# Per-half pair loads and a reordered second-half turn in the up projection, with an earlier first tile in one mixer product's row additions

A Trainium2 kernel in raw Bass, reviewed for correctness before it was run.

## The reference

~~~python
import math
import jax, jax.numpy as jnp
from jax import lax
import numpy as np
D_MODEL = 1024
BATCH = 1
SEQ = 2048
DEPTH = 1
CHUNK = 64
N_META = 16
N_MIXERS = 3
POOL_WINDOWS = (2, 4, 8, 16)
N_POOL_GROUPS = len(POOL_WINDOWS)
POOL_GROUP = D_MODEL // N_POOL_GROUPS
N_HEADS = 8
HEAD_DIM = D_MODEL // N_HEADS
KV_LATENT = D_MODEL // 4
IDX_HEADS = 8
IDX_DIM = 64
TOPK_MAX = 256
Q_BLOCK = 128
CONV_WIDTH = 3
D_FF = -(-8 * D_MODEL // (3 * 256)) * 256
B_PROJ = D_MODEL + KV_LATENT + IDX_HEADS * IDX_DIM + IDX_DIM + IDX_HEADS
ALPHA = (2.0 * DEPTH) ** 0.25
BETA = (8.0 * DEPTH) ** -0.25
LN_EPS = 1e-5
kernel_name = "hybrid_pool_dsa_shortconv_deepnorm_trunk"
def _n_of_kind(kind):
    return (DEPTH - kind + N_MIXERS - 1) // N_MIXERS
def _chunk_ids(t):
    pos = jnp.arange(t)
    return jnp.where(pos < N_META, 0, 1 + (pos - N_META) // CHUNK)
def layer_norm(x, g, b):
    xf = x.astype(jnp.float32)
    mu = jnp.mean(xf, axis=-1, keepdims=True)
    var = jnp.mean(jnp.square(xf - mu), axis=-1, keepdims=True)
    y = (xf - mu) * lax.rsqrt(var + LN_EPS) * g.astype(jnp.float32) + b.astype(jnp.float32)
    return y.astype(x.dtype)
def swiglu_ffn(x, w_gu, w_down):
    gate, up = jnp.split(x @ w_gu, 2, axis=-1)
    return (jax.nn.silu(gate) * up) @ w_down
def pool_mixer(x, w_in, w_group, scale, w_out):
    b, t, _ = x.shape
    u = (x @ w_in).reshape(b, t, N_POOL_GROUPS, POOL_GROUP)
    cs = jnp.cumsum(u.astype(jnp.float32), axis=1)
    cs = jnp.pad(cs, ((0, 0), (1, 0), (0, 0), (0, 0)))
    hi = jnp.arange(t) + 1
    pooled = []
    for g, w in enumerate(POOL_WINDOWS):
        lo = jnp.maximum(hi - w, 0)
        win = cs[:, hi, g] - cs[:, lo, g]
        pooled.append(win / (hi - lo).astype(jnp.float32)[None, :, None])
    pooled = jnp.stack(pooled, axis=2).astype(x.dtype)
    y = jnp.einsum('btgc,gce->btge', pooled - u, w_group).reshape(b, t, D_MODEL)
    return (y * scale) @ w_out
def short_conv_mixer(x, w_in, conv_w, w_out):
    t = x.shape[1]
    bg, cg, hv = jnp.split(x @ w_in, 3, axis=-1)
    z = jnp.pad(cg * hv, ((0, 0), (CONV_WIDTH - 1, 0), (0, 0)))
    conv = sum(z[:, k:k + t] * conv_w[k] for k in range(CONV_WIDTH))
    return (bg * conv) @ w_out
def dsa_mixer(x, n_keys, w_in, w_uk, w_uv, w_out):
    b, t, _ = x.shape
    topk = min(TOPK_MAX, n_keys // 4)
    proj = x @ w_in
    o = 0
    q = proj[..., o:o + D_MODEL].reshape(b, t, N_HEADS, HEAD_DIM); o += D_MODEL
    c_kv = proj[..., o:o + KV_LATENT]; o += KV_LATENT
    q_idx = proj[..., o:o + IDX_HEADS * IDX_DIM].reshape(b, t, IDX_HEADS, IDX_DIM); o += IDX_HEADS * IDX_DIM
    k_idx = proj[..., o:o + IDX_DIM].astype(jnp.float32); o += IDX_DIM
    w_idx = proj[..., o:o + IDX_HEADS]
    nblk = -(-t // Q_BLOCK)
    tp = nblk * Q_BLOCK
    cid_all = _chunk_ids(tp)
    cid_k = cid_all[:t]
    def to_blocks(a):
        a = jnp.pad(a, [(0, 0), (0, tp - t)] + [(0, 0)] * (a.ndim - 2))
        return jnp.moveaxis(a.reshape(b, nblk, Q_BLOCK, *a.shape[2:]), 1, 0)
    def attend_block(args):
        qb, qib, wib, cq = args
        s = jnp.einsum('bqhd,bsd->bqhs', qib.astype(jnp.float32), k_idx)
        score = jnp.einsum('bqhs,bqh->bqs', jax.nn.relu(s), wib.astype(jnp.float32))
        allowed = cid_k[None, :] <= cq[:, None]
        score = jnp.where(allowed[None], score, -jnp.inf)
        top_val, top_idx = lax.top_k(score, topk)
        valid = top_val > -jnp.inf
        kv_sel = jax.vmap(lambda c, i: c[i])(c_kv, top_idx)
        q_lat = jnp.einsum('bqhd,hdl->bqhl', qb, w_uk)
        logits = jnp.einsum('bqhl,bqkl->bqhk', q_lat, kv_sel).astype(jnp.float32)
        logits = jnp.where(valid[:, :, None, :], logits * (HEAD_DIM ** -0.5), -jnp.inf)
        p = jax.nn.softmax(logits, axis=-1).astype(kv_sel.dtype)
        return jnp.einsum('bqhk,bqkl->bqhl', p, kv_sel)
    ctx = lax.map(attend_block, (to_blocks(q), to_blocks(q_idx), to_blocks(w_idx),
                                 cid_all.reshape(nblk, Q_BLOCK)))
    ctx = jnp.moveaxis(ctx, 0, 1).reshape(b, tp, N_HEADS, KV_LATENT)[:, :t]
    out = jnp.einsum('bthl,hld->bthd', ctx, w_uv).reshape(b, t, D_MODEL)
    return out @ w_out
def setup_inputs(seed: int = 0) -> dict:
    key = jax.random.key(seed)
    ks = iter(jax.random.split(key, 32))
    n_a, n_b, n_c = _n_of_kind(0), _n_of_kind(1), _n_of_kind(2)
    def nrm(shape, scale):
        return jax.random.normal(next(ks), shape, jnp.float32) * scale
    def near_one(shape):
        return 1.0 + nrm(shape, 0.02)
    d = D_MODEL
    return {
        "x": nrm((BATCH, SEQ, d), 1.0),
        "meta": nrm((N_META, d), 1.0),
        "a_w_in": nrm((n_a, d, d), d ** -0.5),
        "a_w_group": nrm((n_a, N_POOL_GROUPS, POOL_GROUP, POOL_GROUP), POOL_GROUP ** -0.5),
        "a_scale": near_one((n_a, d)),
        "a_w_out": nrm((n_a, d, d), BETA * d ** -0.5),
        "b_w_in": nrm((n_b, d, B_PROJ), d ** -0.5),
        "b_w_uk": nrm((n_b, N_HEADS, HEAD_DIM, KV_LATENT), HEAD_DIM ** -0.5),
        "b_w_uv": nrm((n_b, N_HEADS, KV_LATENT, HEAD_DIM), KV_LATENT ** -0.5),
        "b_w_out": nrm((n_b, d, d), BETA * d ** -0.5),
        "c_w_in": nrm((n_c, d, 3 * d), d ** -0.5),
        "c_conv": nrm((n_c, CONV_WIDTH, d), CONV_WIDTH ** -0.5),
        "c_w_out": nrm((n_c, d, d), BETA * d ** -0.5),
        "ln_mix_g": near_one((DEPTH, d)),
        "ln_mix_b": nrm((DEPTH, d), 0.02),
        "ffn_w_gu": nrm((DEPTH, d, 2 * D_FF), d ** -0.5),
        "ffn_w_down": nrm((DEPTH, D_FF, d), BETA * D_FF ** -0.5),
        "ln_ffn_g": near_one((DEPTH, d)),
        "ln_ffn_b": nrm((DEPTH, d), 0.02),
    }
def reference(x, meta, a_w_in, a_w_group, a_scale, a_w_out, b_w_in, b_w_uk, b_w_uv,
              b_w_out, c_w_in, c_conv, c_w_out, ln_mix_g, ln_mix_b, ffn_w_gu,
              ffn_w_down, ln_ffn_g, ln_ffn_b):
    b, seq, d = x.shape
    h = jnp.concatenate([jnp.broadcast_to(meta[None].astype(x.dtype), (b, N_META, d)), x], axis=1)
    for i in range(DEPTH):
        kind, j = i % N_MIXERS, i // N_MIXERS
        if kind == 0:
            m = pool_mixer(h, a_w_in[j], a_w_group[j], a_scale[j], a_w_out[j])
        elif kind == 1:
            m = dsa_mixer(h, seq, b_w_in[j], b_w_uk[j], b_w_uv[j], b_w_out[j])
        else:
            m = short_conv_mixer(h, c_w_in[j], c_conv[j], c_w_out[j])
        h = layer_norm(ALPHA * h + m, ln_mix_g[i], ln_mix_b[i])
        h = layer_norm(ALPHA * h + swiglu_ffn(h, ffn_w_gu[i], ffn_w_down[i]), ln_ffn_g[i], ln_ffn_b[i])
    return h[:, N_META:]
_drawn_inputs = setup_inputs
def setup_inputs(seed=0):
    import zlib
    import numpy as np
    out = dict(_drawn_inputs(seed))
    spreads = {}
    factors = {'meta': 8.0, 'a_scale': 6.832, 'ln_mix_b': 2.743, 'ln_ffn_g': 2.882, 'ln_ffn_b': 2.903}
    for name, (base, spread) in spreads.items():
        noise = np.random.default_rng([zlib.crc32(name.encode()), seed]).standard_normal(out[name].shape)
        drawn = base * np.exp(spread * noise) if base else spread * noise
        out[name] = __import__('jax').numpy.asarray(drawn.astype(out[name].dtype))
    for name, factor in factors.items():
        out[name] = (out[name] * factor).astype(out[name].dtype)
    return out
~~~

## The kernel before

This version passed the check below.

Parts that the change does not touch are left out, as marked.

~~~python
import functools
import math
from contextlib import ExitStack
import concourse.bass as bass
from concourse import mybir
F32 = mybir.dt.float32
F32R = mybir.dt.float32r
ALU = mybir.AluOpType
ACT = mybir.ActivationFunctionType
P = 128
TOK = 512
CW = 256
WINDOWS = (2, 4, 8, 16)
GROUPS = len(WINDOWS)
EPS = 1e-5
ALPHA = 2.0 ** 0.25
LO_AT = 32
H = max(WINDOWS)
KB = 1024
NP = 7
def trunk(nc, x, x_t, meta_t, w_in, first_t, second_t, w_group_t, w_out, mix_g, mix_b, w_gu, w_down, ffn_g, ffn_b,
          out, fold_dram, h_dram, hf_dram, af_dram, wt_dram, a22_dram, ft_dram):
    SEQ, D = x.shape
    N_META = meta_t.shape[2]
    JF = w_gu.shape[0]
    KT = D // P
    BLOCKS = SEQ // TOK
    TT = TOK // P
    PAIRS = D // CW
    HALVES = D // TOK
    KC = KT // 2
    MIXC = KT // KC
    CHUNK = KT * CW
# ... lines 34 to 36 left out
    UNITS = 4 * JF
    HALF_UNITS = 2 * JF
    MT = SEQ // 2 // P
    HALF_CHUNKS = 2 * PAIRS + NP
# ... lines 41 to 44 left out
    ADDS = HALVES * TT
    Q = 32
    QT = P // Q
    assert QT == 4 and D // QT == KT * Q
    x_rows = x.rearrange("(n p) d -> p n d", p=P)
    h_rows = h_dram.rearrange("(n p) d -> p n d", p=P)
    out_rows = out.rearrange("(n p) d -> p n d", p=P)
    with ExitStack() as ctx:
        def sb(name, shape, dt=F32):
            return ctx.enter_context(nc.sbuf_tensor(name, shape, dt))
        def sem(name):
            return ctx.enter_context(nc.semaphore(name))
# ... lines 57 to 86 left out
        ss_mix = at("ss_mix", R0 + 96 * KB, [P, 4, KC, P])
        nat_gu = at("nat_gu", N0, [P, 2, QT, D // QT])
        st_gu = at("st_gu", Z0, [P, 4, KC, P])
        ss_gu = at("ss_gu", Z0 + 8 * KB, [P, 4, KC, P])
        FA_AT = (32, 48, 64, 80, 96, 0, 16)
# ... lines 92 to 110 left out
        DA_AT = (X0, X0 + 11 * KB, R0 + 128 * KB)
# ... lines 112 to 122 left out
        shift = sb("shift", [P, TT])
        stats = sb("stats", [P, 2 * MT, HALVES, 6])
        mv = sb("mv", [P, 2 * MT, 2])
        var_eps = sb("var_eps", [P, 2 * MT])
        rstd = sb("rstd", [P, 2 * MT])
        minus_half = sb("minus_half", [P, TT])
        acc = ctx.enter_context(nc.psum_tensor("acc", [P, 6, TOK], F32))
        turn = ctx.enter_context(nc.psum_tensor("turn", [P, 2, TOK], F32))
        raw_landed = [sem("raw_landed0"), sem("raw_landed1")]
        wout_landed = [[sem(f"wout_landed{n}{e}") for e in range(2)] for n in range(2)]
        nat_landed = [sem("nat_landed0"), sem("nat_landed1")]
        x_late_landed = [sem("x_late_landed0"), sem("x_late_landed1")]
        z_landed = [[sem(f"z_landed{e}{j}") for j in range(TT)] for e in range(2)]
        first_landed = sem("first_landed")
        group2_landed = sem("group2_landed")
        meta_landed = sem("meta_landed")
        gb_landed = sem("gb_landed")
        fold_stored = [sem("fold_stored0"), sem("fold_stored1")]
        rows_stored = [[sem(f"rows_stored{e}{j}") for j in range(TT)] for e in range(2)]
        ft_landed = sem("ft_landed")
        ft_stored = sem("ft_stored")
        tf_landed = [sem("tf_landed0"), sem("tf_landed1")]
        tf_stored = [sem("tf_stored0"), sem("tf_stored1")]
        pair_landed = sem("pair_landed")
        st_stored = [sem("st_stored0"), sem("st_stored1")]
        ss_stored = sem("ss_stored")
        a22_stored = sem("a22_stored")
        a22_landed = sem("a22_landed")
        fs_landed = [sem(f"fs_landed{n}") for n in range(3)]
        wr_landed = [sem("wr_landed0"), sem("wr_landed1")]
        a_stored = [sem("a_stored0"), sem("a_stored1"), sem("a_stored2")]
        g_first_stored = sem("g_first_stored")
        sa_landed = sem("sa_landed")
        s_stored = sem("s_stored")
        dwr_landed = [sem("dwr_landed0"), sem("dwr_landed1")]
        dar_landed = [sem("dar_landed0"), sem("dar_landed1")]
        hz_landed = [sem(f"hz_landed{m}") for m in range(MT)]
        hs_landed = [sem("hs_landed0"), sem("hs_landed1")]
        mix_gb_kept = sem("mix_gb_kept")
        mgb_landed = sem("mgb_landed")
        row_landed = [sem(f"row_landed{n}") for n in range(len(rows))]
        row_final = sem("row_final")
        out_stored = sem("out_stored")
        ident_zero = sem("ident_zero")
        ident_ready = sem("ident_ready")
        half_ready = sem("half_ready")
        group_hi_ready = sem("group_hi_ready")
# ... lines 170 to 212 left out
        tf_made = [sem("tf_made0"), sem("tf_made1")]
        turn_done = sem("turn_done")
        turn_taken = sem("turn_taken")
        ss_made = sem("ss_made")
# ... lines 217 to 243 left out
        FINE = 2
        WOUT_PIECES = [[(e, slice(n * TOK, (n + 1) * TOK)) for e in range(2) for n in range(HALVES)] for _ in range(FINE)]
# ... lines 246 to 248 left out
        GROUP_PIECE = [slice(0, TOK), slice(TOK, 2 * TOK), slice(2 * TOK, GROUPS * TOK)]
        GROUP_TILES = [slice(0, 1), slice(1, 2), slice(2, GROUPS)]
# ... lines 251 to 271 left out
        LAST = BLOCKS - 1
        LAST_HALF = LAST // 2
        MIX_END = c_mix(LAST_HALF, NP - 1) + 1
        def mov_of(b):
            return mov[b in (1, 2)]
        LAST_ROWS = (2, 3, 0, 1)
# ... lines 278 to 280 left out
        FORM_D = (d11, d12, d11, d21, d12, e3, d22)
        FORM_SUMS = (0, 0, 6, 5, 7, 2, 0)
        FORM_GROUPS = (2, 4, 0, 0, 0, 0, 8)
        A_BANK = (acc[:, 4, :], acc[:, 5, :], turn[:, 0, :], turn[:, 1, :])
        B_BANK = tuple(acc[:, m, :] for m in range(TT))
        def mix_weights(t):
            return (fold_dram[0], fold_dram[1], ft_dram[1], ft_dram[0], fold_dram[3], ft_dram[2], ft_dram[3])[t]
        ADDED = (0, 0, TT, TT, 3 * TT, 4 * TT, 5 * TT, 6 * TT)
        HALF_ADDS = ADDED[NP]
        ALL_ADDS = 2 * HALF_ADDS
        def added_by(h, t, m):
            return h * HALF_ADDS + ADDED[t] + (2 if t == 3 else 1) * (m + 1)
        def form_ready(eng, h, t):
            if FORM_SUMS[t]:
                eng.wait_ge(sd_made, 7 * h + FORM_SUMS[t])
            else:
                eng.wait_ge(d_ready, 2 * PAIRS * h + FORM_GROUPS[t])
        def out_is_done(eng, h, t, m):
            if m < TT - 1:
                eng.wait_ge(out_done, (NP * h + t) * (TT - 1) + m + 1)
            else:
                eng.wait_ge(chunk_done, c_mix(h, t) + 1)
        def bank(n, which):
            return acc[:, 3 * (n % 2) + which, :]
        bank_d = turn[:, 0, :]
        def st_of(pi):
            return st_mix[pi % 2] if pi < 4 else st_gu
        def pair_rows(pi, a, kk):
            return zm[a][:, pi].rearrange("p (r c) -> p c r", c=KT)[:, kk]
        def turned_block(n):
            a, kh = ((1, 0), (0, 0), (0, 1), (1, 1))[n]
            src = nat_gu[:, a].rearrange("p g (r c) -> p g c r", c=KT)[:, :, kh * KC:(kh + 1) * KC]
            return st_gu[:, n].rearrange("p k (g t) -> p g k t", t=Q), src
        HF_OF = (0, 3, 4, 1, 5, 6, 2)
        def form_of(q):
            return (0, q) if q < NP else (1, (q - NP - 1) % NP)
        def form_place(q):
            half, i = form_of(q)
            return fa[1][0] if q == NP else fa[half][i]
        FS_SLOT = (1, 2, 1, 2, 1, 2, 1, 0, 1, 0, 1, 0, 1, 0)
        def fs_uses(q):
            return FS_SLOT[:q].count(FS_SLOT[q])
        def fs_holder(q):
            return max((r for r in range(q) if FS_SLOT[r] == FS_SLOT[q]), default=None)
        def ss_of(pi):
            return ss_mix if pi < 4 else ss_gu
        def w_source(n, i):
            r = wr[:, n % 2]
            return (r[:, 1], wt[:, 0], wt[:, 1], r[:, 0], r[:, 2], r[:, 3], wt[:, 2])[i]
        W_MADE = (0, 1, 3, 0, 2, 0, 4)
        TURN0 = 5
        FORM_HI = {(0, 3): NP - 1, (HALF_UNITS - 4, 3): NP, (HALF_UNITS - 2, 3): NP + 1}
        FORM_HI.update({(HALF_UNITS - 1, place): NP + q for place, q in ((1, 2), (3, 3), (5, 4), (6, 5))})
        FORM_LO = dict(FORM_HI)
        FORM_LO[0, 4] = FORM_LO.pop((0, 3))
        FORM_HI.update({(HALF_UNITS, 2): NP + 6})
        FORM_LO.update({(HALF_UNITS, 3): NP + 6})
        TF_STEPS = 2 * JF
        TF_UNITS = (tuple(range(3, HALF_UNITS - 2)), (5, 6, 9, 12, 15))
        TF_STEP = [{n: v for v, n in enumerate(units)} for units in TF_UNITS]
        TF_COUNT = [len(units) for units in TF_UNITS]
# ... lines 342 to 347 left out
        def pair_forms(pi):
            return hf_dram[pi // TT].rearrange("f j p n -> j p f n")[pi % TT]
        def turned_in(n):
            step, at_ = (n - TURN0) // 3, (n - TURN0) % 3
            return (TT + step, 2 * at_) if n >= TURN0 and step < TT and at_ < 2 else (None, None)
        ROW_UNIT0 = HALF_UNITS + 2
        assert ROW_UNIT0 + 2 * MT <= UNITS - 4
        TAKES = (1, 1, 1, 1, 1, 2, 1)
# ... lines 356 to 359 left out
        DP = (0, 2, 4, 6, 8, 10)
        DSTEPS = NP * MT
        LATE = 5
        UP_LAST = UNITS - 1
        @block.sync
        def _(sp):
            def load_chunk(c, slot, src):
                if c == c_in(0, 1):
                    sp.wait_ge(wout_lo_ready, wout_before(GROUPS))
                elif c > c_in(0, 1):
                    sp.wait_ge(w_lo_ready, after_fold(c - 2))
                for t in (2, 3, 5, 6):
                    if c == c_mix(0, t):
                        sp.wait_ge(ft_stored, 16 * KC)
                src = src.rearrange("p a b -> p (a b)")
                sp.dma_start(raw_of(c, slot)[:, 0:src.shape[1]], src).then_inc(raw_landed[slot], 16)
            def load_wout(grp):
                if grp == 0:
# ... lines 378 to 391 left out
            def load_z(b, j):
                e = b % 2
                if b >= 2:
                    sp.wait_ge(rows_stored[e][j], 16)
                    sp.wait_ge(turn_done, TT * (j + 1))
                elif not e:
                    sp.wait_ge(group_lo_ready, 3)
# ... lines 399 to 415 left out
            def store_fold(grp):
                sp.wait_ge(fold_a_staged, grp + 1)
                sp.wait_ge(fold_b_staged, grp + 1)
                for ct in range(2):
                    k = 2 * (GROUPS - 1 - grp) + ct
                    dst = fold_dram.rearrange("(n c) p k t -> c k p n t", n=HALVES)[k // KC, k % KC]
                    src = fold_st[:, grp, ct, :].rearrange("p (n t) -> p n t", n=HALVES)
                    sp.dma_start(dst, src).then_inc(fold_stored[grp % 2], 16)
            def load_group2():
                sp.dma_start(group_sb[:, GROUP_PIECE[2]], w_group_t).then_inc(group2_landed, 16)
            def w_down_cols(w, step):
                half = slice(step % 2 * (TOK // 2), (step % 2 + 1) * (TOK // 2))
                return w[:, :, step // 2, half].rearrange("b p n -> p b n")
            def load_tform(e, v):
                if v:
                    sp.wait_ge(tf_made[e], 4 * v)
                elif e == 0:
                    for j in LAST_ROWS[0:2]:
                        sp.wait_ge(rows_stored[1][j], 2 * 16)
                else:
                    sp.wait_ge(fa_lo, NP)
                sp.dma_start(dt_raw[e][:], w_down_cols(w_down, e * TF_COUNT[0] + v)).then_inc(tf_landed[e], 16)
            def store_tform(e, v):
                sp.wait_ge(tf_made[e], 4 * (v + 1))
                sp.dma_start(w_down_cols(wt_dram, e * TF_COUNT[0] + v), dt_t[e][:]).then_inc(tf_stored[e], 16)
            def load_pair(pi):
                half, j = pi // TT, pi % TT
                if pi == TT:
                    sp.wait_ge(fa_lo, NP)
                    for e in range(2):
                        for row in range(TT):
                            sp.wait_ge(rows_stored[e][row], 2 * 16)
                else:
                    sp.wait_ge(turn_done, TT * pi)
                src = h_dram.rearrange("(h a j g t) (q c) -> h j a g q t c", h=2, a=2, j=TT, g=QT, q=QT)[half, j]
                for a in range(2):
                    for n in range(QT):
                        sp.dma_start(nat_gu[:, a, n], src[a, n]).then_inc(pair_landed, 16)
            def load_form(q):
                half, i = form_of(q)
                if q % NP == 0:
                    for n in range(2):
                        sp.wait_ge(st_stored[n], 16 * TT // 2 * (half + 1))
                    sp.wait_ge(ss_stored, 16 * TT * (half + 1))
                if FS_SLOT[q] == 1 and q >= NP:
                    sp.wait_ge(tf_stored[1], 16 * TF_COUNT[1])
                if fs_holder(q) is not None:
                    sp.wait_ge(fa_lo, fs_holder(q) + 1)
                elif q < 2:
                    sp.wait_ge(d_ready, BLOCKS * PAIRS)
                sp.dma_start(fs[FS_SLOT[q]].rearrange("p j k t -> p j (k t)"),
                             hf_dram[half, HF_OF[i]].rearrange("j p n -> p j n")).then_inc(fs_landed[FS_SLOT[q]], 16)
            def store_a22():
                sp.wait_ge(fa_lo, NP + 1)
                sp.dma_start(a22_dram, f32(fa[1][0]).rearrange("p s j k t -> p (s j k t)")).then_inc(a22_stored, 16)
            def load_a22():
                sp.wait_ge(a22_stored, 16)
                sp.wait_ge(prod_done, NP * (HALF_UNITS - 1) + NP - 1)
                sp.dma_start(f32(fa[1][NP - 1]).rearrange("p s j k t -> p (s j k t)"), a22_dram).then_inc(a22_landed, 16)
            def load_unit(n):
                if n == 0:
# ... lines 477 to 494 left out
            def store_s(j):
                sp.wait_ge(s_made, 4 * j + 4)
                for t, src in ((3, sx[:, 0]), (5, sx[:, 1]), (2, sa[:, 0]), (4, sa[:, 1])):
                    sp.dma_start(af_dram[t, :, :, j, :].rearrange("m p t -> p m t"),
                                 src.rearrange("p h t -> p (h t)").rearrange("p (m t) -> p m t", t=P)
                                 ).then_inc(s_stored, 16)
            def load_dw(t, q):
# ... lines 502 to 508 left out
                if blk is None:
                    tforms_stored(sp)
                src = w_down[blk] if blk is not None else wt_dram[{2: 2, 3: 0, 5: 1, 6: 3}[t]]
                sp.dma_start(dwr[:, w % 2, 0:n, :], src[:, DP[q]:DP[q] + n, :]).then_inc(dwr_landed[w % 2], 16)
            def load_da(k):
                if k >= 2:
# ... lines 515 to 645 left out
                store_h(2, j)
            for n in range(UNITS):
                half, jj = n // HALF_UNITS, n // 2
                if n == HALF_UNITS:
                    load_form(NP + 6)
                if n + 2 < UNITS:
                    load_unit(n + 2)
                if n == HALF_UNITS:
                    load_a22()
                if n % 2 == 0 and jj - 1 >= JF:
                    store_s(jj - 1 - JF)
                if n in (3, 4):
                    for j in LAST_ROWS[2 * (n - 3):2 * (n - 2)]:
                        store_h(LAST, j)
                for e in range(2):
                    if n - 1 in TF_STEP[e]:
                        store_tform(e, TF_STEP[e][n - 1])
                if n == TURN0 - 1:
                    sp.wait_ge(a_stored[1], 16 * (n // 2))
                for e in range(2):
                    if n in TF_STEP[e]:
                        load_tform(e, TF_STEP[e][n])
                if turned_in(n + 1)[1] == 0:
                    load_pair(turned_in(n + 1)[0])
                if n == TURN0 + 3 * TT:
                    load_form(NP)
                    load_form(NP + 1)
                if n == HALF_UNITS - 3:
                    store_a22()
                    load_form(NP + 2)
                if n == HALF_UNITS - 1:
                    load_form(NP + 3)
                    load_form(NP + 4)
                    load_form(NP + 5)
                if half and n % 2 == 1:
                    load_sa(jj - JF)
                if n == ROW_UNIT0 - 1:
                    load_mgb()
                if 0 <= n - ROW_UNIT0 + 1 < 2 * MT:
                    load_row(n - ROW_UNIT0 + 1)
                if 0 <= n - ROW_UNIT0 < 2 * MT:
                    store_row(n - ROW_UNIT0)
                if n == UP_LAST - 3:
                    sp.wait_ge(row_final, 16 * 2 * MT)
                    load_dw(0, 0)
                    load_dw(0, 1)
                    load_da(0)
# ... lines 693 to 736 left out
        def _(pool):
# ... lines 738 to 843 left out
            for n in range(UNITS):
                half, jj = n // HALF_UNITS, n // 2
                if n % 2 == 0 and jj - 1 >= JF:
                    s_forms(jj - 1 - JF)
                if turned_in(n - 1)[1] == 2:
                    pair_sums(turned_in(n - 1)[0])
                if n + 2 < UNITS:
                    unit_t123(n + 2)
# ... lines 852 to 874 left out
        def _(pe):
            PARTS = ((0, 1), (0, 0), (1, 0))
            def chunk_is_split(c):
                pe.wait_ge(w_lo_ready, after_fold(c))
            def turn_part(pi, k):
# ... lines 880 to 884 left out
                for n, (a, kk) in enumerate(((1, k), (0, k), (0, KC + k), (1, KC + k))):
                    mm = nc.tensor.transpose(turn[:, k % 2, n * P:(n + 1) * P], pair_rows(pi, a, kk), ident[:])
                mm.then_inc(turn_done, 1)
            def hidden(c, x_of, slot, banks, before=None, between=None):
                chunk_is_split(c)
# ... lines 890 to 1010 left out
            def product(n, i):
                half = n // HALF_UNITS
                pe.wait_ge(wf_lo, NP * n + i + 1)
                if n == 0:
# ... lines 1015 to 1036 left out
                if i == 6:
                    pe.wait_ge(c22_made, n + 1)
                dst = (bank(n, 0), bank_d, bank(n, 1), bank(n, 0), bank(n, 1), bank(n, 2), bank(n, 1))[i]
                slot = (NP * n + i) % 8
                for k in range(KC):
                    for n3, (a, v) in enumerate(PARTS):
                        mm = nc.tensor.matmul(dst, wf[:, slot, a, k, :], fa[half][i][:, v, :, k, :],
                                              start=i < 2 and k == 0 and n3 == 0, stop=k == KC - 1 and n3 == 2,
                                              skip_group_check=True)
# ... lines 1046 to 1083 left out
        def _(act):
# ... lines 1085 to 1096 left out
                               ).then_inc(x_hi_ready, 1)
            def take_turn(pi, k):
                part = TT * pi + k
                act.wait_ge(turn_done, part + 1)
                if k == 0 and pi < 2:
                    act.wait_ge(d_lo_ready, NP)
                if k == 0 and pi >= 2:
                    act.wait_ge(st_stored[pi % 2], 16 * (pi // 2))
                    act.wait_ge(ss_made, 4 * (pi - 1))
                if part == 0:
                    act.wait_ge(mix_gb_kept, 1)
                for n, kk in enumerate((k, KC + k)):
                    nc.scalar.activation(st_of(pi)[:, 2 * n:2 * n + 2, k, :],
                                         turn[:, k % 2, 2 * n * P:2 * (n + 1) * P].rearrange("p (b t) -> p b t", t=P),
                                         ACT.Identity, bias=mix_b_sb[:, kk:kk + 1], scale=mix_g_sb[:, kk:kk + 1]
                                         ).then_inc(turn_taken, 1)
                if k == KC - 1:
                    store_turned(pi)
            def store_turned(pi):
                act.wait_ge(turn_taken, 2 * TT * (pi + 1))
                nc.scalar.dma_start(pair_forms(pi)[:, 0:3, :], st_of(pi)[:, 1:4].rearrange("p f k t -> p f (k t)")
                                    ).then_inc(st_stored[pi % 2], 16)
            def scale_turned(pi, kh):
                act.wait_ge(turn_done, TT * pi + 2 * (kh + 1))
                for k in range(KC):
                    both, kk = st_gu[:, 2 * kh:2 * kh + 2, k, :], kh * KC + k
                    nc.scalar.activation(both, both, ACT.Identity, bias=mix_b_sb[:, kk:kk + 1],
                                         scale=mix_g_sb[:, kk:kk + 1]).then_inc(turn_taken, 1)
                if kh:
                    store_turned(pi)
            def stage_u(b, i):
                act.wait_ge(chunk_done, c_in(b, i) + 1)
                if b or i:
                    act.wait_ge(d_ready, b * PAIRS + i)
                nc.scalar.mul(staged(), pair(i % 2), 1.0 / WINDOWS[GROUPS - 1 - i]).then_inc(u_staged, 1)
            def d_hi(h, t):
                form_ready(act, h, t)
                act.wait_ge(chunk_done, c_in(2 * h, PAIRS - 1) + 1 if t < 2 else c_mix(h, t - 2) + 1)
                nc.scalar.copy(ring[h][t % 2][:, 0], FORM_D[t][:]).then_inc(d_hi_ready, 1)
            def seed_u2(h, m):
                out_is_done(act, h, 0, m)
                act.wait_ge(u_staged, 2 * PAIRS * (h + 1))
                nc.scalar.copy(B_BANK[m], A_BANK[m]).then_inc(u2_seeded, 1)
            def copy_u2(h, m):
                out_is_done(act, h, 2, m)
                nc.scalar.copy(u2[m][:], B_BANK[m]).then_inc(u2_copied, 1)
            def group_hi(n):
# ... lines 1144 to 1191 left out
            def form_hi(q):
                half, i = form_of(q)
                act.wait_ge(fs_landed[FS_SLOT[q]], 16 * (fs_uses(q) + 1))
                if q == NP + 1:
                    act.wait_ge(a22_stored, 16)
                elif half and q > NP:
                    act.wait_ge(prod_done, NP * (HALF_UNITS - 1) + i)
                elif half:
                    for m in range(2):
                        act.wait_ge(st_stored[m], 16 * TT)
# ... lines 1202 to 1298 left out
            for q in range(4, NP):
                unit_hi(0, q)
            def gate_out(jj, q, src):
                if q == 0 and jj == 0:
                    act.wait_ge(fa_lo, NP)
                if q == 0 and jj == JF:
                    act.wait_ge(tf_stored[0], 16 * TF_COUNT[0])
                elif q == 0 and jj:
                    if jj <= JF + 1:
                        act.wait_ge(a_stored[0], 16 * min(jj, JF))
                    else:
                        act.wait_ge(s_made, 4 * (jj - 1 - JF) + 2)
                nc.scalar.activation(g_of(jj)[:, q, :], src, ACT.Silu).then_inc(gate_done, 1)
            def store_a(jj):
                act.wait_ge(up_done, 3 * jj + 3)
# ... lines 1314 to 1330 left out
            def down_w_hi(v):
# ... lines 1332 to 1334 left out
                nc.scalar.copy(dw[:, v % 16, 0, :], dwr[:, w % 2, v % JF % 2, :]).then_inc(dw_hi, 1)
            def new_form(n, place):
                if (n, place) in FORM_HI:
                    form_hi(FORM_HI[n, place])
            for n in range(UNITS):
                jj, gate, nxt = n // 2, n % 2 == 0, n + 1 < UNITS
# ... lines 1341 to 1373 left out
                if nxt:
# ... lines 1375 to 1377 left out
                    unit_hi(n + 1, 3)
                    if turned_in(n)[1] == 2:
                        scale_turned(turned_in(n)[0], 0)
                    if n == HALF_UNITS:
                        store_a(jj - 1)
# ... lines 1383 to 1395 left out
                else:
                    for v in range(4, 8):
                        down_w_hi(v)
                    act_form_hi(1)
                if turned_in(n)[1] == 2:
                    scale_turned(turned_in(n)[0], 1)
                if gate:
                    act.wait_ge(c22_made, n + 1)
# ... lines 1404 to 1435 left out
        def _(dve):
# ... lines 1437 to 1444 left out
            LINKS = [1 + int(math.log2(w)) if w > 2 else 1 for w in reversed(WINDOWS)]
            LINKS_BLOCK = sum(LINKS)
# ... lines 1447 to 1506 left out
            def row_half(h, t, m):
                e, cols = {1: (0, 0), 3: (1, 1), 4: (0, 1), 5: (1, 1), 6: (1, 0)}[t]
                return zm[e][:, m, cols * TOK:(cols + 1) * TOK]
            def add_rows(h, t, tiles=range(TT)):
                for m in tiles:
                    rows_ = row_half(h, t, m)
# ... lines 1513 to 1598 left out
            def mixer_block(b):
                for i in range(PAIRS):
# ... lines 1601 to 1625 left out
                    if b % 2 and i == 1:
                        d_lo(b // 2, 0)
                    if b == 2 or b == 0 and i < PAIRS - 1:
                        x_lo(b + 1, i)
            def mixer_products(h):
                for t in range(NP):
# ... lines 1632 to 1636 left out
                        d_sums(h, 2)
                        pool(2 * h + 1, PAIRS - 1)
                        d_sums(h, PAIRS - 1)
                    if 1 <= t < NP - 1:
                        d_lo(h, t + 1)
                    if t == 1:
                        d_s4(h)
                    if h and t == NP - 1:
                        form_lo(4)
                        unit_lo(0, 0)
                        add_rows(h, t, (0,))
                        unit_lo(0, 1)
                        unit_lo(0, 2)
                        unit_lo(0, 3)
                        add_rows(h, t, range(1, TT))
                        form_lo(5)
                    if t in (2, 5) or h == 0 and t == 6:
                        rows_stats(h, t - 1)
                    if t == 5:
                        stats_are_done(2 * h)
                        aggregate(2 * h)
                    if h == 0 and t in (0, 1, 2, 4):
                        x_lo(2, (0, 1, 2, 4).index(t))
                    if h:
                        for q in ((), (0,), (1,), (2,), (), (), ())[t]:
                            form_lo(q)
                    if t in (1, 3, 4, 5) or h == 0 and t == 6:
                        add_rows(h, t)
                    if h and t == 5:
                        form_lo(3)
            for h in range(2):
                mixer_block(2 * h)
                mixer_block(2 * h + 1)
                mixer_products(h)
            unit_lo(0, 4)
            def up_out(jj, q, src):
                dve.wait_ge(gate_done, 4 * jj + 4)
                nc.vector.tensor_tensor(g_of(jj)[:, q, :], g_of(jj)[:, q, :], src, ALU.mult).then_inc(up_done, 1)
            def finish_h(r):
                if r == 0:
                    dve.wait_ge(mgb_scaled, 1)
                n = r % len(rows)
                dve.wait_ge(row_landed[n], 16 * (r // len(rows) + 1))
                nc.vector.tensor_tensor(rows[n][:], rows[n][:], mgb[:, 0, :], ALU.mult).then_inc(row_gained, 1)
                dve.wait_ge(row_gained, r + 1)
                nc.vector.tensor_tensor(rows[n][:], rows[n][:], mgb[:, 1, :], ALU.add).then_inc(row_ready, 1)
            def act_form_lo(k):
                dve.wait_ge(da_hi, k + 1)
                nc.vector.tensor_tensor(da[k % 3][:, 1], dar[:, k % 2], f32(da[k % 3][:, 0]), ALU.subtract
                                        ).then_inc(da_lo, 1)
            def down_w_lo(v):
                dve.wait_ge(dw_hi, v + 1)
                w = v // JF * len(DP) + v % JF // 2
                nc.vector.tensor_tensor(dw[:, v % 16, 1, :], dwr[:, w % 2, v % JF % 2, :], f32(dw[:, v % 16, 0, :]),
                                        ALU.subtract).then_inc(dw_lo, 1)
            def new_form(n, place):
                if (n, place) in FORM_LO:
                    form_lo(FORM_LO[n, place])
            def turn_block(n, place):
                pi, step = turned_in(n)
                if pi is None:
                    return
                if step + place == 0:
                    dve.wait_ge(pair_landed, 16 * 2 * QT * (pi - TT + 1))
                    dve.wait_ge(st_stored[(pi - 1) % 2], 16 * ((pi + 1) // 2))
                    dve.wait_ge(ss_made, 4 * pi)
                dst, src = turned_block(step + place)
                nc.vector.transpose(dst, src).then_inc(turn_done, 1)
            for n in range(UNITS):
                jj, gate, nxt = n // 2, n % 2 == 0, n + 1 < UNITS
                if n and nxt:
                    unit_lo(n + 1, 0)
                    new_form(n, 0)
                if n and gate:
                    dve.wait_ge(prod_done, NP * n)
                    up_out(jj - 1, 1, bank(n - 1, 1))
                if turned_in(n)[1] == 2:
                    turn_block(n, 0)
                if n and nxt:
                    unit_lo(n + 1, 1)
                    new_form(n, 1)
                    unit_lo(n + 1, 2)
                    new_form(n, 2)
                dve.wait_ge(prod_done, NP * n + 3)
                dve.wait_ge(s5_taken, n + 1)
                if n == 0:
                    dve.wait_ge(added, added_by(LAST_HALF, NP - 1, 2))
                if n >= 2 and gate:
                    dve.wait_ge(gate_done, 4 * jj)
                nc.vector.tensor_tensor(bank(n, 2), s5[:], bank(n, 1), ALU.add).then_inc(c_seeded, 1)
# ... lines 1727 to 1729 left out
                elif nxt:
                    new_form(n, 3)
                    if turned_in(n)[1] == 2:
                        turn_block(n, 1)
                    unit_lo(n + 1, 3)
                    if turned_in(n)[1] == 0:
                        turn_block(n, 0)
                else:
# ... lines 1738 to 1746 left out
                if gate:
# ... lines 1748 to 1755 left out
                    if jj - 1 > JF:
                        dve.wait_ge(s_made, 4 * (jj - 1 - JF) + 2)
                    dst = g_of(jj)[:, 3, :]
                else:
                    if jj:
                        dve.wait_ge(up22_done, jj)
                    dst = up22[:]
                nc.vector.tensor_tensor(dst, s5[:], bank(n, 1), ALU.add).then_inc(c22_made, 1)
                if n == 0:
                    for q in range(4):
# ... lines 1766 to 1770 left out
                if nxt:
                    unit_lo(n + 1, 4)
                    if turned_in(n)[1] == 0:
                        turn_block(n, 1)
                else:
# ... lines 1776 to 1795 left out
            def take(k):
# ... lines 1797 to 1800 left out
                if t == 0:
                    dve.wait_ge(hz_landed[m], 16)
                    nc.vector.tensor_tensor(z0[:, m, 0, :], z0[:, m, 0, :], down_bank(k), ALU.add).then_inc(taken, 1)
                    return
                src, dst = ((None, None), (z0[:, m, 0], z0[:, m, 0]), (z1[:, m, 0], z1[:, m, 0]),
                            (z1[:, m, 0], z1[:, m, 1]), (z0[:, m, 1], z0[:, m, 1]),
                            (z1[:, m, 0], z1[:, m, 0]))[t]
# ... lines 1808 to 1812 left out
                if t == 5:
                    dve.wait_ge(h2_added, m + 1)
                nc.vector.tensor_tensor(dst, src, down_bank(k), ALU.add).then_inc(taken, 1)
                if t == 5:
                    nc.vector.tensor_tensor(z1[:, m, 1], z1[:, m, 1], down_bank(k), ALU.add).then_inc(taken, 1)
            ROWS0 = BLOCKS * ADDS
            def half_stats(r, h, half):
                nc.vector.bn_stats(stats[:, r, h, :], half).then_inc(stats_done, 1)
            def c21(m):
                return down_bank((NP - 1) * MT + m)
# ... lines 1823 to 1832 left out
            def center(r, zz):
                for dst, src, cols in (((zz, zz, slice(0, D)),) if r < MT else
                                       ((zz[:, 0, :], c21(r - MT), slice(0, TOK)),
                                        (zz[:, 1, :], zz[:, 1, :], slice(TOK, D)))):
                    if r < MT:
                        dst = src = zz.rearrange("p h t -> p (h t)")
                    nc.vector.scalar_tensor_tensor(out=dst, in0=src, scalar=mv[:, r, 0:1], in1=gb[:, 0, cols],
                                                   op0=ALU.subtract, op1=ALU.mult).then_inc(centered, 1)
            def row_apply(r, zz):
# ... lines 1842 to 1857 left out
            for k in range(DSTEPS):
# ... lines 1859 to 1861 left out
                if k:
                    take(k - 1)
                    pt, pm = (k - 1) // MT, (k - 1) % MT
                    if pt in (4, 6):
                        finish_row(pt, pm)
                        if pt == 6 or pm < LATE:
                            scale_row(pt, pm)
                    if pt == 5:
# ... lines 1870 to 1889 left out
def kernel(**inputs):
# ... lines 1891 to 1927 left out
    args = [nc.dram_tensor(n, a.shape, mb.dt.from_np(a.dtype), kind="ExternalInput").ap() for n, a in arrays.items()]
    args.append(nc.dram_tensor("out", (seq, d), f32, kind="ExternalOutput").ap())
    args.append(nc.dram_tensor("fold_dram", (GROUPS, P, kt // 2, TOK), f32, kind="Internal").ap())
    args.append(nc.dram_tensor("h_dram", (seq, d), f32, kind="Internal").ap())
    args.append(nc.dram_tensor("hf_dram", (2, NP, TOK // P, P, kt // 2 * P), f32, kind="Internal").ap())
    args.append(nc.dram_tensor("af_dram", (NP, seq // 2 // P, P, jf, P), f32, kind="Internal").ap())
    args.append(nc.dram_tensor("wt_dram", (4, P, jf, d // 2), f32, kind="Internal").ap())
    args.append(nc.dram_tensor("a22_dram", (P, 2 * TOK * kt // 2), f32, kind="Internal").ap())
    args.append(nc.dram_tensor("ft_dram", (4, P, kt // 2, TOK), f32, kind="Internal").ap())
# ... lines 1937 to 1940 left out
~~~

## The change

The second half's normalised rows come back from `h_dram` into `nat_gu` and are transposed on the vector engine into `st_gu`. The change splits each pair's load by `a`, with one semaphore per half. The `a=1` half is fetched a unit ahead, and the `a=0` half is fetched during the unit that turns `a=1`. The four transposes run in the order given by `TURN_ORDER`, so each half is consumed whole. In the last mixer half, the first tile of product 3 is added to the rows before the form work, so its PSUM bank is released sooner.

~~~diff
--- before.py
+++ after.py
@@ -142,9 +142,9 @@
         ft_landed = sem("ft_landed")
         ft_stored = sem("ft_stored")
         tf_landed = [sem("tf_landed0"), sem("tf_landed1")]
         tf_stored = [sem("tf_stored0"), sem("tf_stored1")]
-        pair_landed = sem("pair_landed")
+        pair_landed = [sem("pair_landed0"), sem("pair_landed1")]
         st_stored = [sem("st_stored0"), sem("st_stored1")]
         ss_stored = sem("ss_stored")
         a22_stored = sem("a22_stored")
         a22_landed = sem("a22_landed")
@@ -306,8 +306,9 @@
         def st_of(pi):
             return st_mix[pi % 2] if pi < 4 else st_gu
         def pair_rows(pi, a, kk):
             return zm[a][:, pi].rearrange("p (r c) -> p c r", c=KT)[:, kk]
+        TURN_ORDER = (0, 3, 1, 2)
         def turned_block(n):
             a, kh = ((1, 0), (0, 0), (0, 1), (1, 1))[n]
             src = nat_gu[:, a].rearrange("p g (r c) -> p g c r", c=KT)[:, :, kh * KC:(kh + 1) * KC]
             return st_gu[:, n].rearrange("p k (g t) -> p g k t", t=Q), src
@@ -437,21 +438,20 @@
                 sp.dma_start(dt_raw[e][:], w_down_cols(w_down, e * TF_COUNT[0] + v)).then_inc(tf_landed[e], 16)
             def store_tform(e, v):
                 sp.wait_ge(tf_made[e], 4 * (v + 1))
                 sp.dma_start(w_down_cols(wt_dram, e * TF_COUNT[0] + v), dt_t[e][:]).then_inc(tf_stored[e], 16)
-            def load_pair(pi):
+            def load_pair(pi, a):
                 half, j = pi // TT, pi % TT
                 if pi == TT:
                     sp.wait_ge(fa_lo, NP)
                     for e in range(2):
                         for row in range(TT):
                             sp.wait_ge(rows_stored[e][row], 2 * 16)
                 else:
                     sp.wait_ge(turn_done, TT * pi)
-                src = h_dram.rearrange("(h a j g t) (q c) -> h j a g q t c", h=2, a=2, j=TT, g=QT, q=QT)[half, j]
-                for a in range(2):
-                    for n in range(QT):
-                        sp.dma_start(nat_gu[:, a, n], src[a, n]).then_inc(pair_landed, 16)
+                src = h_dram.rearrange("(h a j g t) (q c) -> h j a g q t c", h=2, a=2, j=TT, g=QT, q=QT)[half, j, a]
+                for n in range(QT):
+                    sp.dma_start(nat_gu[:, a, n], src[n]).then_inc(pair_landed[a], 16)
             def load_form(q):
                 half, i = form_of(q)
                 if q % NP == 0:
                     for n in range(2):
@@ -665,9 +665,11 @@
                 for e in range(2):
                     if n in TF_STEP[e]:
                         load_tform(e, TF_STEP[e][n])
                 if turned_in(n + 1)[1] == 0:
-                    load_pair(turned_in(n + 1)[0])
+                    load_pair(turned_in(n + 1)[0], 1)
+                if turned_in(n)[1] == 0:
+                    load_pair(turned_in(n)[0], 0)
                 if n == TURN0 + 3 * TT:
                     load_form(NP)
                     load_form(NP + 1)
                 if n == HALF_UNITS - 3:
@@ -1116,9 +1118,9 @@
                 act.wait_ge(turn_taken, 2 * TT * (pi + 1))
                 nc.scalar.dma_start(pair_forms(pi)[:, 0:3, :], st_of(pi)[:, 1:4].rearrange("p f k t -> p f (k t)")
                                     ).then_inc(st_stored[pi % 2], 16)
             def scale_turned(pi, kh):
-                act.wait_ge(turn_done, TT * pi + 2 * (kh + 1))
+                act.wait_ge(turn_done, TT * pi + 3 + kh)
                 for k in range(KC):
                     both, kk = st_gu[:, 2 * kh:2 * kh + 2, k, :], kh * KC + k
                     nc.scalar.activation(both, both, ACT.Identity, bias=mix_b_sb[:, kk:kk + 1],
                                          scale=mix_g_sb[:, kk:kk + 1]).then_inc(turn_taken, 1)
@@ -1656,12 +1658,16 @@
                         stats_are_done(2 * h)
                         aggregate(2 * h)
                     if h == 0 and t in (0, 1, 2, 4):
                         x_lo(2, (0, 1, 2, 4).index(t))
+                    if h and t == 3:
+                        add_rows(h, t, (0,))
                     if h:
                         for q in ((), (0,), (1,), (2,), (), (), ())[t]:
                             form_lo(q)
-                    if t in (1, 3, 4, 5) or h == 0 and t == 6:
+                    if h and t == 3:
+                        add_rows(h, t, range(1, TT))
+                    elif t in (1, 3, 4, 5) or h == 0 and t == 6:
                         add_rows(h, t)
                     if h and t == 5:
                         form_lo(3)
             for h in range(2):
@@ -1696,12 +1702,14 @@
                 pi, step = turned_in(n)
                 if pi is None:
                     return
                 if step + place == 0:
-                    dve.wait_ge(pair_landed, 16 * 2 * QT * (pi - TT + 1))
+                    dve.wait_ge(pair_landed[1], 16 * QT * (pi - TT + 1))
                     dve.wait_ge(st_stored[(pi - 1) % 2], 16 * ((pi + 1) // 2))
                     dve.wait_ge(ss_made, 4 * pi)
-                dst, src = turned_block(step + place)
+                elif step + place == 2:
+                    dve.wait_ge(pair_landed[0], 16 * QT * (pi - TT + 1))
+                dst, src = turned_block(TURN_ORDER[step + place])
                 nc.vector.transpose(dst, src).then_inc(turn_done, 1)
             for n in range(UNITS):
                 jj, gate, nxt = n // 2, n % 2 == 0, n + 1 < UNITS
                 if n and nxt:
~~~

## The check

The check is the build for the chip, then a run in the instruction-level simulator with its race detector on. The run must end, and the outputs must be finite and agree with the reference within bounds. The ways it can end:

A. it passes
B. a data race: two accesses to the same memory (SBUF, PSUM or DRAM) that nothing orders, a PSUM bank conflict among them
C. a semaphore race: a wait that different increments can meet, or an increment or clear that is not ordered with a wait and can change what the wait sees
D. deadlock or hang: instructions wait on each other for ever, whether the build finds the cycle, the simulator stops, or the run times out
E. NaN or inf turns up in an output or on the way
F. wrong values: finite, but they differ from the reference by more than the check allows
G. a read of memory that was never written or still holds another tile's data, or an access out of bounds
H. the build refuses the kernel: no space, an operand or instruction that the hardware rules do not allow, or a check of the builder such as low-precision accumulation
I. the chip stops the program with an error

## The review, before the run

**Turn order and layout.** `turned_block` still maps n to (a, kh) as (1,0), (0,0), (0,1), (1,1) and writes `st_gu[:, n]`. With `TURN_ORDER = (0, 3, 1, 2)`, step 0 turns blocks 0 and 3, both from `a=1`. Step 2 turns blocks 1 and 2, both from `a=0`. The waits match: `pair_landed[1]` at index 0 and `pair_landed[0]` at index 2. Every block is still turned exactly once.

**Landing counts.** Each `load_pair(pi, a)` issues QT=4 DMAs of 16, which is 64 per pair and half. The waits are `16 * QT * (pi - TT + 1)`: 64, 128, 192 and 256. No later load can supply part of a count. The next load of the same half waits for `turn_done >= TT * pi`, and the DVE reaches that value only after passing both landing waits of the previous pair.

**`nat_gu` reuse.** The `a=1` loads are issued at units 4, 7, 10 and 13; the `a=0` loads at 5, 8, 11 and 14. For pi=5 both wait for `turn_done >= 20`. That is 16 PE turns plus all four DVE turns of pi=4, so no reader is left. The `a=0` write overlaps only reads of `nat_gu[:, 1]`, which are different bytes. For pi=4 both calls wait for all `rows_stored` at 32, so the `h_dram` reads are ordered after the stores.

**`st_gu` reuse.** Block 3 is now written one unit earlier, at unit 5 for the first pair. The step-0 waits cover the whole buffer: `st_stored[(pi - 1) % 2]` for the previous store and `ss_made >= 4 * pi` for the Pool sums. For pi=4 the old `zm` rows are covered through SP's `rows_stored` waits, carried by `pair_landed[1]`.

**`scale_turned`.** kh=0 touches blocks 0 and 1, ready after the third turn. kh=1 touches blocks 2 and 3, ready after the fourth. `TT * pi + 3 + kh` is exactly that. Block 2 may be written while blocks 0:2 are scaled, but the bytes are disjoint. `turn_taken` still gains 8 per pair, so `store_turned` and its threshold hold.

**Deadlock around the turn.**
- ACT in unit 6 waits for count 19 after `unit_hi(7, 3)`.
- DVE supplies it at `turn_block(6, 0)`, before `unit_lo(7, 1)` and before its `s5_taken` wait. Ahead of it stand only `unit_lo(7, 0)`, the products of unit 5, and `up_out`.
- That turn needs the SP load at n=5. It sits behind `load_unit(7)`, `store_tform(0, 1)` and two `load_tform` calls, which need the forms of unit 5, the weight form of unit 4, and `fa_lo >= NP`.
- None needs DVE past the turn in unit 6. At n=8, 11 and 14 SP likewise needs only earlier units' weight forms and the turns of the previous pair.
- Since `load_unit(n + 2)` precedes the new load in each trip, the form pipeline is not starved.

**Row additions.** For h=1, t=3 the order becomes tile 0, `form_lo(2)`, tiles 1 to 3. `added` still gains two per tile in tile order, so `added_by` stays right. `add_rows` already accepts partial tiles at t=6. The new dependency is that `form_lo(2)` follows product (1,3) tile 0. That product needs chunk (1,3) and `d_lo(1, 3)`, the latter done at t=2. `load_form(4)` waits for `fa_lo >= 3`. A cycle would require SP to issue it before chunk (1,3), or ACT to run `form_hi(4)` before `copy_u2(1, 0)` or before that chunk's weight work. `form_lo(4)` is consumed only at t=6, and chunk loads run about two ahead, so neither order is plausible.

**Build.** The source slice keeps the same shape as before. One more semaphore makes about 150 by estimate, against the 256 on the core that the Trainium skill's overview page gives, of which some are reserved. Numerics are unchanged.

**Least trust:** the SP and ACT order around `load_form(4)` and `form_hi(4)` in the last mixer half, which lies in omitted lines. Next is where `tf_made` is incremented.

A 0.89, B 0.03, C 0.01, D 0.04, E 0.005, F 0.01, G 0.005, H 0.01, I 0.00

Forecast: A

## The result

The version passed the check. It also gave the right result on a Trainium2 chip.

## An earlier try

An earlier version of this change failed with a semaphore race:

~~~text
SemaphoreRace: DVE (I-13618) waits for semaphore $138 pair_landed >= 64, which can be met by SP (I-397) (incremented it to 16), SP (I-398) (incremented it to 32), SP (I-399) (incremented it to 48), SP (I-400) (incremented it to 64) and also by SP (I-418) (incremented it to 80), SP (I-419) (incremented it to 96), SP (I-420) (incremented it to 112), SP (I-421) (incremented it to 128): on hardware the wait may pass after either.
~~~

From that version to this one:

~~~diff
--- before.py
+++ after.py
@@ -137,19 +137,19 @@
         group2_landed = sem("group2_landed")
         meta_landed = sem("meta_landed")
         gb_landed = sem("gb_landed")
         fold_stored = [sem("fold_stored0"), sem("fold_stored1")]
         rows_stored = [[sem(f"rows_stored{e}{j}") for j in range(TT)] for e in range(2)]
         ft_landed = sem("ft_landed")
         ft_stored = sem("ft_stored")
         tf_landed = [sem("tf_landed0"), sem("tf_landed1")]
         tf_stored = [sem("tf_stored0"), sem("tf_stored1")]
-        pair_landed = sem("pair_landed")
+        pair_landed = [sem("pair_landed0"), sem("pair_landed1")]
         st_stored = [sem("st_stored0"), sem("st_stored1")]
         ss_stored = sem("ss_stored")
         a22_stored = sem("a22_stored")
         a22_landed = sem("a22_landed")
         fs_landed = [sem(f"fs_landed{n}") for n in range(3)]
         wr_landed = [sem("wr_landed0"), sem("wr_landed1")]
         a_stored = [sem("a_stored0"), sem("a_stored1"), sem("a_stored2")]
         g_first_stored = sem("g_first_stored")
         sa_landed = sem("sa_landed")
@@ -444,19 +444,19 @@
                 if pi == TT:
                     sp.wait_ge(fa_lo, NP)
                     for e in range(2):
                         for row in range(TT):
                             sp.wait_ge(rows_stored[e][row], 2 * 16)
                 else:
                     sp.wait_ge(turn_done, TT * pi)
                 src = h_dram.rearrange("(h a j g t) (q c) -> h j a g q t c", h=2, a=2, j=TT, g=QT, q=QT)[half, j, a]
                 for n in range(QT):
-                    sp.dma_start(nat_gu[:, a, n], src[n]).then_inc(pair_landed, 16)
+                    sp.dma_start(nat_gu[:, a, n], src[n]).then_inc(pair_landed[a], 16)
             def load_form(q):
                 half, i = form_of(q)
                 if q % NP == 0:
                     for n in range(2):
                         sp.wait_ge(st_stored[n], 16 * TT // 2 * (half + 1))
                     sp.wait_ge(ss_stored, 16 * TT * (half + 1))
                 if FS_SLOT[q] == 1 and q >= NP:
                     sp.wait_ge(tf_stored[1], 16 * TF_COUNT[1])
                 if fs_holder(q) is not None:
@@ -1653,22 +1653,26 @@
                         add_rows(h, t, range(1, TT))
                         form_lo(5)
                     if t in (2, 5) or h == 0 and t == 6:
                         rows_stats(h, t - 1)
                     if t == 5:
                         stats_are_done(2 * h)
                         aggregate(2 * h)
                     if h == 0 and t in (0, 1, 2, 4):
                         x_lo(2, (0, 1, 2, 4).index(t))
+                    if h and t == 3:
+                        add_rows(h, t, (0,))
                     if h:
                         for q in ((), (0,), (1,), (2,), (), (), ())[t]:
                             form_lo(q)
-                    if t in (1, 3, 4, 5) or h == 0 and t == 6:
+                    if h and t == 3:
+                        add_rows(h, t, range(1, TT))
+                    elif t in (1, 3, 4, 5) or h == 0 and t == 6:
                         add_rows(h, t)
                     if h and t == 5:
                         form_lo(3)
             for h in range(2):
                 mixer_block(2 * h)
                 mixer_block(2 * h + 1)
                 mixer_products(h)
             unit_lo(0, 4)
             def up_out(jj, q, src):
@@ -1693,23 +1697,23 @@
                                         ALU.subtract).then_inc(dw_lo, 1)
             def new_form(n, place):
                 if (n, place) in FORM_LO:
                     form_lo(FORM_LO[n, place])
             def turn_block(n, place):
                 pi, step = turned_in(n)
                 if pi is None:
                     return
                 if step + place == 0:
-                    dve.wait_ge(pair_landed, 16 * QT * (2 * (pi - TT) + 1))
+                    dve.wait_ge(pair_landed[1], 16 * QT * (pi - TT + 1))
                     dve.wait_ge(st_stored[(pi - 1) % 2], 16 * ((pi + 1) // 2))
                     dve.wait_ge(ss_made, 4 * pi)
                 elif step + place == 2:
-                    dve.wait_ge(pair_landed, 16 * QT * 2 * (pi - TT + 1))
+                    dve.wait_ge(pair_landed[0], 16 * QT * (pi - TT + 1))
                 dst, src = turned_block(TURN_ORDER[step + place])
                 nc.vector.transpose(dst, src).then_inc(turn_done, 1)
             for n in range(UNITS):
                 jj, gate, nxt = n // 2, n % 2 == 0, n + 1 < UNITS
                 if n and nxt:
                     unit_lo(n + 1, 0)
                     new_form(n, 0)
                 if n and gate:
                     dve.wait_ge(prod_done, NP * n)
~~~

## Why

**Landing counts.** This is the place the earlier try decides. There both halves of `nat_gu` counted on one `pair_landed`, with a first wait of `16 * QT * (2 * (pi - TT) + 1)`. At pi=4 that is 64, the wait in the tool message. The message lists four SP increments to 16, 32, 48 and 64, which are the QT=4 DMAs of one half. It then lists four more to 80 through 128, which are the other half.

The `a=1` load is issued at n=4 and the `a=0` load at n=5. Nothing makes SP wait at n=5 for the DVE to pass its first wait. With eight DMAs in flight, 64 could be made up of pieces from both halves. The DMA page of the Trainium skill warns of exactly this when DMAs in flight share a semaphore.

The version before the change also used one semaphore but asked for all eight DMAs at once. The next pair's load stood behind `sp.wait_ge(turn_done, TT * pi)`, so no later increment could help.

**The repair.** `.then_inc(pair_landed[a], 16)` gives each half its own counter, waited on at 64, 128, 192 and 256. For pi=5 either load needs `turn_done >= 20`. The DVE reaches 20 only after its last transpose of pi=4, so after both landing waits of pi=4. No increment of a later pair can meet an earlier wait.

**Reuse of `nat_gu`.** The same `turn_done` wait closes it: all four transposes that read the old pair are done. The `a=0` DMAs run beside transposes of `nat_gu[:, 1]`, which are other bytes. This needs an order that takes both `a=1` blocks first, as `TURN_ORDER = (0, 3, 1, 2)` does. Blocks 0 and 3 are the two with a=1 in `turned_block`. In plain order the second transpose would be block 1, which reads `a=0`, before the `pair_landed[0]` wait at index 2. That slip was not run.

**Scaling in place.** `scale_turned(pi, 0)` reads and rewrites blocks 0 and 1. In the new order block 1 is the third transpose, so the wait must be at least `TT * pi + 3`. The old threshold, `TT * pi + 2`, would have passed after blocks 0 and 3, leaving ACT and the DVE unordered on block 1 (not run). kh=1 still asks for all four.

**Progress.** In unit 6, ACT's wait for 19 comes after `unit_hi(n + 1, 3)`. The DVE's third transpose of the pair is `turn_block(n, 0)`, ahead of `unit_lo(n + 1, 1)`. The `a=0` load it needs is issued at n=5, after `load_unit(n + 2)` and the weight-form stores and loads of that trip.

**Row additions.** For h=1, t=3, tile 0 is added before `form_lo(2)` and tiles 1 to 3 after it. Tile order is kept, so the two counts per tile in `added_by` stay true. The `elif` matters: a plain `if` would have added all four tiles a second time (not run). The earlier try lacked this split and stopped on the semaphore race, so it says nothing about it. The passing run covers it.

**Not settled.** The bodies of `add_rows` and `load_unit` are mostly left out. That they cause no stall rests on the passing run. The evidence gives no timing, so it does not show whether either move makes the kernel faster.

## On a chip

A simulator pass does not exercise every order in which the 16 DMA engines may finish, and one right result on the chip does not either. That the landing waits hold in any order rests on the code, with one counter per half and `turn_done` between pairs. Why a shared counter would not hold rests on the Trainium skill's DMA page.

## The review in hindsight

The forecast was right. The deciding step was "No later load can supply part of a count", backed by the `turn_done >= TT * pi` wait in front of the next load. That is the property the earlier try lacked between the two halves. The review took the two semaphores as given and did not work out that the `a=0` loads at n=5 can be in flight while the DVE still waits for `a=1`, which is why one counter cannot serve both.

The formula `TT * pi + 3 + kh` in `scale_turned` and its count of 19 in unit 6, the issue trips, and the place of `turn_block` in unit 6 were all counted correctly. One argument stayed open. For `form_lo(2)` behind tile 0 of product 3, the review ended with "neither order is plausible", a judgement and not an ordering line. The lines that would close it are left out, and the review named that place as least trusted.

## What to carry to other kernels

When one load is split so that its parts are issued and awaited at different times, check whether a later part can be in flight before the wait for the earlier part has passed. If it can while the earlier part is still in flight, a running total on one semaphore does not name which part landed: give each part its own counter, or wait for every part in flight. Then check that no later round can raise a counter before the wait for the present round has passed. When the order of the consumers changes too, recompute every threshold that stood for a particular set of finished pieces.
